# A change to a kernel

A Trainium2 kernel in Tile. Each change is traced through the code before it is run; then its result is given, and at the end why.

## The inputs

From the reference program:

~~~python
D_MODEL = 1024
BATCH = 1
SEQ = 2048
DEPTH = 1
CHUNK = 64
POOL_WIDTH = D_MODEL // 2
POOL_GROUPS = 4
POOL_GROUP_DIM = POOL_WIDTH // POOL_GROUPS
POOL_WINDOWS = (2, 4, 8, 16)
CONV_WIDTH = D_MODEL // 2
CONV_K = 31
D_FF = 4 * D_MODEL
IN_COLS = POOL_WIDTH + 2 * CONV_WIDTH + 2 * D_MODEL
EPS = 1e-6
kernel_name = "hybrid_pool_conformer_conv_gated_block"
_drawn_inputs = setup_inputs
def setup_inputs(seed: int = 0) -> dict:
    key = jax.random.key(seed)
    ks = jax.random.split(key, 20)
    L, D = DEPTH, D_MODEL
    nrm = lambda k, shape, fan_in: jax.random.normal(k, shape, jnp.float32) * (fan_in ** -0.5)
    gain = lambda k, shape: 1.0 + 0.05 * jax.random.normal(k, shape, jnp.float32)
    return {
        "x": jax.random.normal(ks[0], (BATCH, SEQ, D), jnp.float32),
        "norm_mix_pre": gain(ks[1], (L, D)),
        "w_in": nrm(ks[2], (L, D, IN_COLS), D),
        "pool_w": nrm(ks[3], (L, POOL_GROUPS, POOL_GROUP_DIM, POOL_GROUP_DIM), POOL_GROUP_DIM),
        "pool_scale": gain(ks[4], (L, POOL_WIDTH)),
        "w_pool_out": nrm(ks[5], (L, POOL_WIDTH, D), POOL_WIDTH),
        "conv_w": nrm(ks[6], (L, CONV_K, CONV_WIDTH), CONV_K),
        "conv_b": 0.02 * jax.random.normal(ks[7], (L, CONV_WIDTH), jnp.float32),
        "conv_ln_g": gain(ks[8], (L, CONV_WIDTH)),
        "conv_ln_b": 0.02 * jax.random.normal(ks[9], (L, CONV_WIDTH), jnp.float32),
        "w_conv_out": nrm(ks[10], (L, CONV_WIDTH, D), CONV_WIDTH),
        "w_o": nrm(ks[11], (L, D, D), D),
        "norm_mix_post": gain(ks[12], (L, D)),
        "norm_mlp_pre": gain(ks[13], (L, D)),
        "w_up": nrm(ks[14], (L, D, D_FF), D),
        "w_down": nrm(ks[15], (L, D_FF, D), D_FF),
        "norm_mlp_post": gain(ks[16], (L, D)),
    }
def setup_inputs(seed=0):
    import zlib
    import numpy as np
    out = dict(_drawn_inputs(seed))
    spreads = {}
    factors = {'conv_b': 3.583, 'conv_ln_b': 6.818}
    for name, (base, spread) in spreads.items():
        noise = np.random.default_rng([zlib.crc32(name.encode()), seed]).standard_normal(out[name].shape)
        drawn = base * np.exp(spread * noise) if base else spread * noise
        out[name] = __import__('jax').numpy.asarray(drawn.astype(out[name].dtype))
    for name, factor in factors.items():
        out[name] = (out[name] * factor).astype(out[name].dtype)
    return out
~~~

## The kernel

This version passes the check below. Parts that the changes do not touch are left out, as marked.

~~~python
from contextlib import ExitStack, contextmanager, nullcontext
import concourse.bass as bass
import concourse.tile as tile
from concourse import mybir
from concourse._compat import with_exitstack
from concourse.masks import make_identity
F32 = mybir.dt.float32
F32R = mybir.dt.float32r
I32 = mybir.dt.int32
AF = mybir.ActivationFunctionType
ALU = mybir.AluOpType
NOSYNC = mybir.DependencyInfo(mybir.DependencyClass.NoSync, mybir.DependencyReason.SCHED_ONLY)
P = 128
D = 1024
SEQ = 2048
T = 512
TB = 1024
NB = SEQ // TB
DC = D // P
CPS = DC // 2
# ... lines 21 to 23 left out
DFF = 4096
SLABS = DFF // D
# ... lines 26 to 28 left out
AHEAD = 260
# ... lines 30 to 45 left out
START = ((0, 1), (0, 2), (1, 2), (1, 1), (0, 5), (0, 6), (0, 3), (0, 7))
START += ((1, 6), (0, 4), (1, 5), (1, 7), (1, 3), (1, 4))
ORDER = (1, 2, 6, 5, 7, 3, 4)
# ... lines 49 to 65 left out
):
    nc = tc.nc
    def pool(name, bufs, stack=ctx, **kw):
# ... lines 69 to 74 left out
    p_ws = pool("pws", 2)
# ... lines 76 to 83 left out
    def mk(pl, tag, dt=F32, shape=(P, TB)):
        return pl.tile(list(shape), dt, tag=tag, name=nm(tag))
    def dram(tag, shape=(P, TB), dt=F32):
        return p_dram.tile(list(shape), dt, tag=nm(tag), name=nm(tag))
# ... lines 88 to 91 left out
    def add(o, a, b):
        return nc.vector.tensor_tensor(o, a, b, op=ALU.add)
    def sub(o, a, b):
        return nc.vector.tensor_tensor(o, a, b, op=ALU.subtract)
    def mul(o, a, b):
        return nc.vector.tensor_tensor(o, a, b, op=ALU.mult)
    def load(o, src):
        return nc.sync.dma_start(o, src)
    def aside(o, src):
        return nc.gpsimd.dma_start(o, src)
# ... lines 102 to 104 left out
    def mark(i):
        marks[i.ins.engine] = i.ins
        return i
    def ordered(i):
        to = marks.get(mybir.EngineType.PE)
        if to is not None:
            tc.add_manual_dep(i.ins, to.name, NOSYNC, reason="main line")
# ... lines 112 to 126 left out
    def behind():
        traced = nc.cur_bb.bb.instructions
        last, at = traced[-1], dict(marks)
        yield
        start = next(k for k in reversed(range(len(traced))) if traced[k] is last) + 1
        for i in traced[start:]:
            to = at.get(i.engine, at.get(mybir.EngineType.PE))
            if to is not None:
                tc.add_manual_dep(i, to.name, NOSYNC, reason="background")
# ... lines 136 to 159 left out
    fd, lod = {}, {}
    def col(i):
        return cst[:, i : i + 1]
    def split(src, pl, tag):
        hi = mk(pl, tag, F32R)
        lo = mk(pl, tag, F32R)
        nc.scalar.copy(hi, src)
        sub(lo, src, f32(hi))
        return hi, lo
    def split_w(src, n=TB, low=None, home=None):
        hi = mk(*(home or (p_wh, "wh")), F32R)
        lo = mk(*(home or (p_wl, "wl")), F32R)
        nc.scalar.copy(hi[:, :n], src[:, :n])
        if low is None:
            sub(lo[:, :n], src[:, :n], f32(hi[:, :n]))
        else:
            load(f32(lo), low)
        return hi, lo
    ahead = [AHEAD]
    def load_w(src, key):
        with tc.high_priority(offset=ahead[0]):
            raw = mk(p_wr, "wr")
            load(raw, src)
            known = kept.get((key, "low"))
# ... lines 184 to 203 left out
    def matmuls(ps, w, at, rhs, start=True, stop=True, main=True):
# ... lines 205 to 223 left out
    def product(ps, w, cells, start=True, stop=True):
# ... lines 225 to 233 left out
    def weight_parts(src, key, b, keep, raw):
        s = {}
        def get(q):
            if q not in raw:
                raw[q] = mk(p_wr, "wr")
                load(raw[q], src[q])
            return raw[q]
# ... lines 241 to 265 left out
        def part(i):
# ... lines 267 to 286 left out
    def token_parts(ops, raw, pl, tag, tmp, order=(1, 2, 5, 6, 3, 7, 4)):
# ... lines 288 to 298 left out
        t1, t2 = {}, {}
        def first(j):
# ... lines 301 to 305 left out
        of = {
            1: lambda j: raw(*B[0][j]),
            2: lambda j: raw(*B[2][j]),
            5: first,
            6: second,
            8: lambda j: raw(*B[1][j]),
# ... lines 312 to 375 left out
    class Plain:
# ... lines 377 to 380 left out
        def get(self, q):
            self.raw[q] = mk(p_wr, "wr")
            load(self.raw[q], self.src[q])
        def part(self, job):
# ... lines 385 to 439 left out
    def run_first(o, p, bg, dve):
        jobs = [(o, (m, 1, k)) for m in (0, 1) for k in (0, 1)]
# ... lines 442 to 449 left out
    def run_octets(octets, bg, left=None, soon=3):
        jobs = [(octets[k], i) for k, i in START]
# ... lines 452 to 458 left out
    G = T // P
    def small(tag, n, dt=F32):
        return mk(p_sm, tag, dt, (P, 2 * G))[:, :n]
    def root_acc(st, ss, inv_n, at=0, start=None, stop=True):
# ... lines 463 to 469 left out
    def idle(n, tile, to=None):
        for k in range(n):
# ... lines 472 to 475 left out
            if to is not None and k == 0:
                tc.add_manual_dep(i, to.name, NOSYNC, reason="in order")
# ... lines 478 to 549 left out
        for i, part in enumerate((yh, yl)):
# ... lines 551 to 584 left out
        with tc.high_priority(offset=URGENT):
            return spread_pe(spread_dve(root_dve(st), tmp))
    def spread_steps(y, tmp, lag, got):
        halves = range(y.shape[1] // G)
# ... lines 589 to 599 left out
        def add(self, src, scale=1.0, own=False):
            sq = src if own else mk(*self.tmp)
            nc.scalar.activation(sq, src, AF.Square, scale=scale)
            if self.ss is None:
                self.ss = sq
            else:
                add(self.ss, self.ss, sq)
# ... lines 607 to 614 left out
    early = ExitStack()
# ... lines 616 to 619 left out
    BIG, TR = (p_big, "big"), (p_tr, "tr")
    W = HALO + TB
    def tr(dt=F32):
# ... lines 623 to 636 left out
        def get(c, t):
            if (c, t) not in kept:
                kept[c, t] = make(c, t)
            return kept[c, t]
        return get
    def load_x(b, x, keys=ORDER_X):
        for c, t in keys:
            x[c, t] = mk(*BIG)
# ... lines 645 to 647 left out
    def first_half(o):
        with tc.high_priority(offset=URGENT):
# ... lines 650 to 659 left out
    class FirstNorm:
        def __init__(self, t, r):
            self.t, self.r = t, r[:, t * T : (t + 1) * T]
        def squares(self):
            sq = Squares(TR)
# ... lines 665 to 690 left out
    def first_parts(ops, cells):
        for k in (0, 1):
            ops["u", k] = []
            for j in (0, 1):
                c = 2 * k + j
                hi, lo = mk(*BIG, F32R), mk(*BIG, F32R)
                with tc.high_priority(offset=URGENT):
# ... lines 698 to 704 left out
                ops["u", k].append((hi, lo))
                yield
        yield from token_parts(ops, cells, *BIG, TR, (1, 2, 8, 3, 5, 6, 7, 4))
    r_in = {}
    def in_stats(b):
        r = mk(p_ss, "r", F32, (P, W))[:, :TB]
        for t in (0, 1):
            sq = Squares(TR)
# ... lines 713 to 722 left out
            yield from inv_rms_steps([ss], inv_d, TR, 4, got)
        r_in[b] = r
    def input_parts(b, ops):
# ... lines 726 to 731 left out
        yield from token_parts(ops, lazily(make), *BIG, TR)
    def block_out(a, b):
        if b is None:
            return a
        o = tr()
        mark(add(o, a, b))
        return o
    def glu(b, parts):
        def one(u):
            sg = {}
            def sink(m, t, ps, s):
                g = block_out(ps, s)
                if m == 0:
                    sg[t] = g if s is not None else tr()
                    mark(nc.scalar.activation(sg[t], g, AF.Sigmoid))
# ... lines 747 to 758 left out
    def pool_in(b, parts):
        def sink(m, t, ps, s):
            o = block_out(ps, s)
            if o is ps:
                o = tr()
                mark(nc.scalar.copy(o, ps))
# ... lines 765 to 768 left out
    def gate(b, parts, at, to, lab, keep):
        def one(u):
            def sink(m, t, ps, s):
                g = block_out(ps, s)
                o = tr() if g is ps else g
                mark(nc.scalar.activation(o, g, AF.Sigmoid))
                store(to[b, u + 2 * m, t], o)
# ... lines 776 to 778 left out
    def conv_steps(b, groups, ahead=True):
        def get(c):
            v = window(TAPS - 1 + TB)
            load(v, vd[c][:, b * TB : b * TB + TAPS - 1 + TB])
            return v
        v = None
        for c in groups:
            if v is None:
# ... lines 787 to 811 left out
    def norm_steps(b, lag):
        yield 3 if b else 1
        sh, sl = split(sums[b], *TR)
# ... lines 815 to 830 left out
        for c in range(CC):
            if c + 2 < CC:
                prefetch(c + 2)
            sub(y[c], y[c], mu)
# ... lines 835 to 843 left out
        halves = [ss[:, t * T : (t + 1) * T] for t in (0, 1)]
        def got(t, rb):
            nc.scalar.copy(r[:, t * T : (t + 1) * T], rb)
        yield from inv_rms_steps(halves, inv_c, TR, lag, got)
# ... lines 848 to 867 left out
    def pool_weight():
# ... lines 869 to 871 left out
        sub(pw[1], raw, f32(pw[0]))
    def pool_steps(b, alone):
        def get(g):
            s, u = window(W), tr()
            load(s, ud[g][:, b * TB : b * TB + W])
            load(u, ud[g][:, HALO + b * TB : HALO + b * TB + TB])
            return s, u
        s, u = get(0)
        yield 1
        for g in range(CC):
# ... lines 882 to 900 left out
            hl = split(u, *TR)
# ... lines 902 to 913 left out
    def cell_of(d, homes):
        hi, lo = (mk(*home, F32R) for home in homes)
        load(f32(lo), d)
        return hi, lo
    def parted(hi, lo):
        nc.scalar.copy(hi, f32(lo))
        sub(lo, f32(lo), f32(hi))
        return hi, lo
    def fetch(d, b):
        with tc.high_priority(offset=60):
            cells = [cell_of(d[b, c, 0], (BIG, BIG)) for c in range(CC)]
            return [parted(*c) for c in cells]
    def fetch_spread(d, b):
        homes = [BIG] * CC + [(p_ws, "ws")] * 2 + [TR] * 2
        cells = [cell_of(d[b, c, 0], (homes[c], homes[CC + c])) for c in range(CC)]
        return [parted(*c) for c in cells]
    def half(cells, t):
        return [tuple(p[:, t * T : (t + 1) * T] for p in hl) for hl in cells]
    def ahead_by_one(keys, fetch_one, n=1):
        coming = []
        for i, k in enumerate(keys):
            while len(coming) <= n and i + len(coming) < len(keys):
                coming.append(fetch_one(keys[i + len(coming)]))
            yield k, coming.pop(0)
    def branch_a(b, mixed, bg):
        def gate_of(k):
            sg = tr()
            with tc.high_priority(offset=150) if b else nullcontext():
# ... lines 942 to 944 left out
        for (c, t), sg in ahead_by_one(keys, gate_of, 2):
# ... lines 946 to 948 left out
            for q in (0, 1):
                i = matmuls(ps[:, q * T : (q + 1) * T], w, CC * q, half(mixed, t))
            mark(i)
            flush()
            with tc.high_priority(offset=URGENT):
                mark(mul(sg, ps, sg))
            load(mad[b, c, t], sg)
            bg()
    def merge(b, bg, made=none):
        z = fetch(zd, b)
        merged = {}
        def gate_of(k):
            sg, ma = tr(), tr()
            with tc.high_priority(offset=100) if b else nullcontext():
# ... lines 963 to 966 left out
        for (c, t), (sg, ma) in ahead_by_one(keys, gate_of, 1 + b):
# ... lines 968 to 970 left out
            for q in (0, 1):
                i = matmuls(ps[:, q * T : (q + 1) * T], w, CC * q, half(z, t))
            mark(i)
            flush()
            mark(mul(sg, ps, sg))
            if b:
                merged[c, t] = mk(*BIG)
                add(merged[c, t], sg, ma)
                made(merged, {(1, 1): 2, (2, 0): 1, (2, 1): 1, (3, 0): 1}.get((c, t), 0))
            else:
                add(sg, sg, ma)
                merged[c, t] = split(sg, *BIG)
# ... lines 983 to 985 left out
    def out_proj(b, merged, halves, bg, made, early=none):
        o, x, rbs = {}, {}, {}
        chain = None
        def make(c, t):
            mul(two(o[c, t]), two(o[c, t]), per_token(rbs[t]))
            add(x[c, t], x[c, t], o[c, t])
            aside(x1d[b, c, t], x[c, t])
# ... lines 993 to 995 left out
        for ts in halves:
            sq = {t: Squares(TR) for t in ts}
            for c in range(CPS):
                ws = [load_w(w_o[c % 2, 2 * (c // 2) + i], ("wo", c, i)) for i in (0, 1)]
                for t in ts:
                    ps = psum("wo")
                    for i in (0, 1):
                        for k in (0, 1):
                            i_mm = matmuls(
                                ps[:, i * T : (i + 1) * T], ws[k], 4 * i,
# ... lines 1006 to 1008 left out
                    mark(i_mm)
                    flush()
                    o[c, t] = mk(*BIG)
# ... lines 1012 to 1014 left out
                    if (c, t) == (1, 1):
                        early()
                    if chain is not None:
                        with behind():
                            if next(chain, 0) == 0 and c >= 2:
                                made(raw, 2)
            for t in ts:
                for c in range(CPS):
                    x[c, t] = mk(*BIG)
                    aside(x[c, t], xt[b, c, t])
            def roots(ts=ts, sq=sq):
                def got(k, rb):
                    rbs[ts[k]] = rb
                with tc.high_priority(offset=URGENT):
                    ss = [sq[t].total() for t in ts]
                if ts == halves[-1]:
                    yield 1
                with tc.high_priority(offset=URGENT):
# ... lines 1033 to 1035 left out
                    next(g)
# ... lines 1037 to 1042 left out
    def merged_parts(ops, cells):
        raw = lambda c, t: cells[c, t]
        t1, t2 = {}, {}
        def minus(a, b, home=TR):
            o = mk(*home)
            sub(o, a, b)
            return o
        def part(i, j, x):
            ops.setdefault(i, []).append(split(x, *BIG))
        J = (0, 1)
        for j in J:
            part(1, j, raw(j, 0))
            yield
        for j in J:
            t1[j] = minus(raw(j, 1), raw(j, 0), BIG)
        yield
        for j in J:
            part(2, j, raw(2 + j, 0))
            yield
        for j in J:
            t2[j] = minus(raw(2 + j, 1), t1[j], BIG)
            part(6, j, t2[j])
            yield
        for j in J:
            part(7, j, minus(raw(2 + j, 1), raw(j, 1)))
            yield
        for j in J:
            part(4, j, minus(raw(2 + j, 0), t2[j]))
            yield
        for j in J:
            part(5, j, t1[j])
            yield
        for j in J:
            part(3, j, raw(2 + j, 1))
            yield
    def out_weights(u):
        src, s = w_o[u], {}
        def get(q):
            t = mk(p_wr, "wr")
            load(t, src[q])
            return t
        def source(i):
            if i == 6:
                s[1], s[2] = fo(), fo()
                add(s[1], get(2), get(3))
                sub(s[2], s[1], get(0))
# ... lines 1089 to 1091 left out
            if i == 3:
                sub(s[2], get(1), s[2])
                return s[2]
            if i == 7:
                t = mk(p_ws, "ws")
                sub(t, get(0), get(2))
# ... lines 1098 to 1100 left out
        def part(i):
            with tc.high_priority(offset=AHEAD):
                known = kept[("wo", *low[i]), "low"] if i in low else None
                return split_w(source(i), low=known)
        return part
    def out_proj_2(b, cells, made):
        o, x, rbs = {}, {}, {}
        sq = {t: Squares(TR) for t in (0, 1)}
        weight = [out_weights(u) for u in (0, 1)]
        ps, held = {}, {}
# ... lines 1111 to 1117 left out
        def hold(key, p):
            held[key] = tr()
            mark(nc.scalar.copy(held[key], p))
        def sink(c, t, p, s):
            o[c, t] = mk(*BIG)
            if s is not None:
                with tc.high_priority(offset=300):
                    mark(add(o[c, t], p, s))
# ... lines 1126 to 1128 left out
        def fetch_x(t):
            for c in range(CPS):
                x[c, t] = mk(*BIG)
                load(x[c, t], xt[b, c, t])
        def roots(t):
            def got(_, rb):
                rbs[t] = rb
            with tc.high_priority(offset=URGENT):
                st = root_pe(sq[t].total(), inv_n=inv_d)
                g = spread_steps(root_dve(st), None, 1, got)
                next(g)
# ... lines 1140 to 1143 left out
        for n, (u, i) in enumerate(WO):
# ... lines 1145 to 1154 left out
            elif i == 2:
                sink(u, 0, p, held[u, 1])
            elif i == 4:
                sink(u + 2, 0, p, None)
            elif i == 5:
# ... lines 1160 to 1170 left out
            with behind():
                for _ in range(STEPS.get((u, i), 0)):
                    next(chain, 0)
                if (u, i) in MADE:
                    made(raw, 2)
        return roots(1)
    def mlp_scale(b, buf):
        st = None
        for t in (0, 1):
# ... lines 1180 to 1190 left out
            if st is None:
# ... lines 1192 to 1206 left out
    def mlp_up(b, parts):
        def one(u):
            f, other = {}, {}
            late = (b and u >= 2) or u >= 4
            def fetch_other():
                h = u - SLABS
                for k, at in (
                    (("T3", (1, h, (0, 0))), ("T2", (1, h, "T1")), ("T4", (0, u, (0, 0))))
                    if u >= SLABS else (("T1", (0, u, (0, 0))),)
                ):
                    other[k] = fo()
                    load(other[k], fd[at])
            def sink(m, t, ps, s):
                o = tr()
                if s is not None:
                    mark(add(o, ps, s))
                    ps = o
                mark(nc.scalar.activation(o, ps, AF.Relu))
                nc.scalar.activation(o, o, AF.Square)
                f[m, t] = o
                def keep(i, cell, how=load):
                    fd[b, u, i] = dram("fd")
                    how(fd[b, u, i], cell)
                if (m, t) != (0, 1) or not late:
                    keep((m, t), o, store)
                if b and (m, t) == (0, 0):
                    for k, d in other.items():
                        if k == "T4":
                            sub(d, d, other["T2"])
                        else:
                            sub(d, o, d)
                        keep(k, d, aside)
                if len(f) == 3 and (1, 0) not in f:
                    d = tr()
                    sub(d, f[1, 1], f[0, 1])
                    keep("t3", d)
                    if late:
                        sub(f[0, 1], f[0, 1], f[0, 0])
                        keep("t1", f[0, 1])
                    if late:
# ... lines 1247 to 1249 left out
                if late and (m, t) == (1, 0):
                    h = tr()
                    sub(h, o, f["e"])
                    keep("t4", h)
            o = Octet(w_up, u, b, parts, sink, "up", "sums" if u < 2 else None)
            return then(fetch_other, o, 2 if u == 1 else 1) if b else o
        return [one(u) for u in range(2 * SLABS)]
    def chain_of(*gens):
        for g in gens:
            yield from g
    class Lane:
        def __init__(self, rate, *gens):
            self.rate, self.gens, self.credit, self.wait = rate, list(gens), 0, 0
        def __call__(self):
            if self.wait:
                self.wait -= 1
                return
            self.credit += self.rate
            while self.credit >= 1 and self.gens:
                self.credit -= 1
                n = next(self.gens[0], 0)
                if n == 0:
                    self.gens.pop(0)
                    self.credit += 1
                elif n:
                    self.wait, self.credit = n - 1, 0
        def empty(self):
            with behind():
                for g in self.gens:
                    drain(g)
            self.gens = []
    lanes = []
    def bg():
        with behind():
            for lane in lanes:
# ... lines 1285 to 1288 left out
    def empty():
        for lane in lanes:
            lane.empty()
        lanes.clear()
# ... lines 1293 to 1302 left out
    def opening():
        act = InOrder(mybir.EngineType.Activation)
        idle(20, root_psum())
        with tc.high_priority(offset=URGENT):
            halves = o1.by_halves(0, 0, 0)
            parts.step()
            next(halves)
            parts.need(("u", 0))
            drain(halves)
# ... lines 1312 to 1319 left out
        with tc.high_priority(offset=URGENT):
# ... lines 1321 to 1328 left out
        with tc.high_priority(offset=URGENT):
# ... lines 1330 to 1337 left out
        with tc.high_priority(offset=URGENT):
# ... lines 1339 to 1346 left out
        with tc.high_priority(offset=URGENT):
# ... lines 1348 to 1353 left out
        with tc.high_priority(offset=URGENT):
# ... lines 1355 to 1360 left out
    tail = Lane(1.9, conv_steps(0, (0,)))
    stats = Lane(1, in_stats(1))
    def then(f, o, at=4):
        was = o.run
        def run(i, *a):
            was(i, *a)
            if i == at:
                f()
        o.run = run
        return o
    def after_glu():
        ahead[0] = AHEAD
        lanes.append(tail)
    def more():
        pool_weight()
        tail.gens.append(chain_of(pool_steps(0, True), conv_steps(0, (1, 2, 3), False)))
        tail.rate = 3
    pi = pool_in(0, parts)[0]
    run_first(o1, then(lambda: lanes.append(stats), then(after_glu, o2, 6)), bg, dve)
    run(
        [then(more, pi)],
# ... lines 1382 to 1385 left out
    stats.empty()
# ... lines 1387 to 1389 left out
    lanes.clear()
# ... lines 1391 to 1398 left out
    rest = [marked(chain_of(*rest), "conv")]
    lanes += [Lane(4, *rest, marked(norm_steps(0, 1), "norm"))]
    def parting():
        lanes[0].rate = 2.2
    def pooling():
        lanes[0].rate = 2.8
        lanes.append(Lane(1.7, pool_steps(1, False)))
        lanes.append(Lane(1.5, behind_all(conv_steps(1, (0, 1, 2, 3)), "conv", ("windows", 1))))
    pi = pool_in(1, parts)[0]
    g1 = glu(1, parts), gate(1, parts, 3, sad, "ga", "lows")
    run(
        [then(pooling, then(parting, pi, 5))],
# ... lines 1411 to 1414 left out
    conv1 = lanes.pop()
    empty()
    conv1.rate = 0.5
    lanes.append(conv1)
# ... lines 1419 to 1421 left out
    parts = Parts(lambda ops: token_parts(ops, lambda c, t: parts.raw(c, t), *BIG, TR))
    chain = out_proj(
        0, merged, ((0,), (1,)), bg, parts.some, lambda: fetched.extend(fetch_spread(mxd, 1))
    )
    lanes.clear()
    mixed = fetched
    n = [0]
    def step():
        n[0] += 1
        if n[0] <= 3:
            with behind():
                next(chain, None)
# ... lines 1434 to 1438 left out
    conv1.gens.append(norm_steps(1, 2))
    lanes.append(conv1)
    level = {}
    def level_weights(part, n, home, third=None):
        def get(s, o, home):
            t = home()
            (load if part == 1 else aside)(t, w_down[2 * s + o, part - 1])
            return t
        def kept_as(k, t):
            level[part, k, n] = dram("level")
            aside(level[part, k, n], t)
        a21, a22 = get(n, 1, home), get(n + 2, 1, home)
        yield 1
        a11 = get(n, 0, third or home)
        if part > 1:
            yield
        add(a22, a21, a22)
        kept_as(5, a22)
        yield
        sub(a21, a11, a21)
        kept_as(7, a21)
        yield
        sub(a11, a22, a11)
        kept_as(6, a11)
        a12 = get(n + 2, 0, home)
        yield part
# ... lines 1465 to 1470 stand in the diff
    lanes.append(Lane(1, when_idle(level_weights(2, 0, window, lambda: mk(p_y, "y")), 42)))
    def faster():
        conv1.rate = 2.8
    octs = mlp_up(0, parts)
    then(faster, octs[1])
    run(octs, soon=3)
    empty()
    early.close()
    p_fo = pool("pfo", 6)
# ... lines 1480 to 1486 stand in the diff
            yield from mlp_scale(b, FO)
    wsum = {}
    def weight_down(i, s, o, home=None):
        def get(q):
            t = mk(p_wr, "wr")
            load(t, w_down[2 * s + o, q] if isinstance(q, int) else wsum[s, o])
            return t
        def joined(op, p, q):
            t = mk(p_ws, "ws")
            op(t, get(p), get(q))
            if i in (5, 6):
                wsum[s, o] = dram("wsum")
                load(wsum[s, o], t)
            return t
        with tc.high_priority(offset=AHEAD):
            if i == 5:
                return split_w(joined(add, 2, 3))
            if i == 6:
# ... lines 1505 to 1519 stand in the diff
            3: ((1, 1), None),
        }[i]
        with tc.high_priority(offset=AHEAD):
            cells = []
            for j in (0, 1):
                u = 2 * s + j
                lo = mk(*home, F32R)
                t = f32(lo)
                load(t, fd[b, u, a])
                if m is not None:
                    t2 = mk(*home)
                    load(t2, fd[b, u, m])
                    (add if i == 6 else sub)(t2, t, t2)
                    t = t2
                    if i == 6:
                        t4 = mk(*FO)
                        load(t4, fd[b, u, (1, 0)])
                        sub(t4, t4, t)
                        fd[b, u, "t4"] = dram("fd")
                        aside(fd[b, u, "t4"], t4)
                hi = mk(*hi_home, F32R)
                nc.scalar.copy(hi, t)
                sub(lo, t, f32(hi))
                cells.append((hi, lo))
# ... lines 1544 to 1550 stand in the diff
            elif first:
                acc[o, b] = psum("down")
            product(acc[o, b], w[o], cells, start=first, stop=s == LAST)
            if s == LAST:
                last_product(i, o, b, acc[o, b])
            bg()
    c00, c01, c11, u = {}, {}, {}, {}
    def last_product(i, o, b, ps):
        k = o, b
        def taken(c):
            c[k] = mk(*BIG)
            for h, p in spans(ps):
                mark(nc.scalar.copy(c[k][:, h], p))
        def to(c, of):
            for h, p in spans(ps):
                mark(add(c[:, h], of[:, h], p))
        if i == 5:
            taken(c11)
        elif i == 6:
            u[k], c01[k] = mk(*BIG), mk(*BIG)
            to(u[k], c00[k])
            mark(add(c01[k], u[k], c11[k]))
# ... lines 1573 to 1582 stand in the diff
    class Finish:
        def __init__(self, b, t):
            self.b, self.t, self.x, self.ready = b, t, {}, {}
            self.order = (0, 1, 2, 3)
        def fetch(self, cells):
            for c in cells:
                self.x[c] = mk(*BIG)
                load(self.x[c], x1d[self.b, c, self.t])
        def squares(self, sq, c):
            y = self.ready[c]
            sq.add(y, SQ)
            gained(y, y, C_MPOST, c)
        def steps(self, lag, sooner=0, behind_total=3):
            sq = Squares(FO)
            for c in self.order:
                while c not in self.ready:
                    yield 1
                with tc.high_priority(offset=sooner):
                    self.squares(sq, c)
                yield
            with tc.high_priority(offset=sooner):
# ... lines 1604 to 1606 left out
            dg = spread_dve(root_dve(st, q2[self.b, self.t]), FO)
# ... lines 1608 to 1610 left out
            for c in self.order:
                y = self.ready[c]
# ... lines 1613 to 1615 left out
            for c in self.order:
                aside(out[self.b, c, self.t], self.ready[c])
            yield
        def first_squares(self):
            sq = Squares(FO)
            self.fetch(self.order)
            for c in self.order[:3]:
                while c not in self.ready:
# ... lines 1624 to 1628 left out
    HT = T // 2
    HG = G // 2
    def at_end(f, w, cells):
# ... lines 1632 to 1634 left out
        ps = psum("down")
        first = psum("rb")
        rbs = {}
        line = InOrder(
            mybir.EngineType.PE, mybir.EngineType.DVE, mybir.EngineType.Activation
        )
        line.last[mybir.EngineType.PE] = marks[mybir.EngineType.PE]
        def at(tile, h):
            return two(tile)[:, :, h * HT : (h + 1) * HT]
        def slab(h, s):
            rhs = [tuple(x[:, h * HT : (h + 1) * HT] for x in p) for p in cell_rhs(cells[s])]
            for q in (0, 1):
                to = h * T + q * HT
                matmuls(
                    ps[:, to : to + HT], w[s], 4 * q, rhs,
                    start=s == 0 and q == 0, stop=s == LAST, main=False,
                )
        def joined(h):
            of = ps[:, h * T : (h + 1) * T].rearrange("p (c t) -> p c t", c=2)
            add(at(y, h), at(y, h), of)
        def squared(h):
            sq = mk(*FO)[:, :T].rearrange("p (c t) -> p c t", c=2)
# ... lines 1657 to 1663 left out
        def sums(h, parts, st, start, stop):
            for n, part in enumerate(parts):
                for g in range(HG):
                    nc.tensor.matmul(
                        st[:, g : g + 1], part[:, g * P : (g + 1) * P], inv_d,
# ... lines 1669 to 1682 left out
        def times(h, c):
            m = at(f.ready[c], h)
            mul(m, m, rbs[h][:, :HT].unsqueeze(1).to_broadcast([P, 2, HT]))
        def plus(h, c):
            x = at(f.x[c], h)
            add(x, x, at(f.ready[c], h))
            load(two(out[f.b, c, f.t])[:, :, h * HT : (h + 1) * HT], x)
        with tc.high_priority(offset=URGENT):
            for s in range(SLABS):
                slab(0, s)
            joined(0)
# ... lines 1694 to 1702 left out
            f.ready[c] = y
# ... lines 1704 to 1707 left out
            joined(1)
# ... lines 1709 to 1711 left out
            idle(IDLE[0], first[:, :T])
            sq = squared(1)
            sums(1, [sq[:, 0], sq[:, 1]], st, False, True)
            idle(IDLE[1], first[:, :T])
            rbs[1] = spread_whole(root(st))
            for n in f.order[:2]:
                times(1, n)
                x = at(f.x[n], 1)
                nc.gpsimd.tensor_tensor(x, x, at(f.ready[n], 1), op=ALU.add)
                load(two(out[f.b, n, f.t])[:, :, HT:], x)
            scaled = {}
            for k, n in enumerate(f.order[2:]):
                scaled[n] = ps[:, k * T : (k + 1) * T].rearrange("p (c t) -> p c t", c=2)
                mul(
                    scaled[n], at(f.ready[n], 1),
                    rbs[1][:, :HT].unsqueeze(1).to_broadcast([P, 2, HT]),
                )
            n = f.order[2]
            x = at(f.x[n], 1)
            add(x, x, scaled[n])
            load(two(out[f.b, n, f.t])[:, :, HT:], x)
            for i, queue in enumerate((store, load)):
                x = at(f.x[c], 1)[:, i]
                add(x, x, scaled[c][:, i])
                queue(two(out[f.b, c, f.t])[:, i, HT:], x)
        line()
    fin = {(b, t): Finish(b, t) for b in range(NB) for t in (0, 1)}
# ... lines 1739 to 1745 stand in the diff
        fill["cells"] = token_cells(*FILL, FO, FO)
    def filler():
        s, i, b = FILL
        cells = fill.pop("cells")
        for o in (0, 1):
            w = weight_down(i, s, o)
            ps = psum("down")
            product(ps, w, cells)
            t = tr()
            mark(nc.scalar.copy(t, ps))
            fill[o, b] = dram("acc")
            store(fill[o, b], t)
            bg()
    LEVEL = ORDER
    def level_weight(part, p, n):
# ... lines 1761 to 1767 stand in the diff
        b, at, k = {
            1: (0, 0, cell), 2: (0, SLABS, cell), 3: (1, SLABS, cell),
            5: (1, 0, T + "1"), 6: (1, SLABS, T + "2"), 7: (1, SLABS, T + "3"),
            4: (1, SLABS, T + "4"),
        }[p]
        return fd[b, u + at, k]
    def level_loads(part, p, homes, units=range(SLABS)):
        with tc.high_priority(offset=AHEAD):
            los = [mk(*homes, F32R) for _ in units]
            for u, lo in zip(units, los):
                load(f32(lo), level_cell(part, p, u))
        return los
    def level_cells():
        def get(u, which):
            b, v = {22: (1, u + SLABS), 12: (1, u), 11: (0, u), 21: (0, u + SLABS)}[which]
            t = mk(*(BIG if u % 2 else FO))
            aside(t, fd[b, v, (1, 0)])
            return t
        def kept_as(k, v, t):
            fd[1, v, k] = dram("fd")
            aside(fd[1, v, k], t)
        NEED = (22, 12, 11, 21)
        here = {}
        for k in NEED:
            here[k] = get(0, k)
            yield
        for u in range(SLABS):
            there = {}
            for k in NEED:
                if u + 1 < SLABS:
                    there[k] = get(u + 1, k)
                if k == 22:
                    t = mk(*(BIG if u % 2 else FO))
                    sub(t, here[22], here[12])
                    kept_as("V3", u + SLABS, t)
                elif k == 12:
                    sub(here[12], here[12], here[11])
                    kept_as("V1", u, here[12])
                elif k == 11:
                    sub(here[22], here[22], here[12])
                    kept_as("V2", u + SLABS, here[22])
                else:
                    sub(here[21], here[21], here[22])
# ... lines 1811 to 1816 stand in the diff
    sums_of, taken_of = {}, {}
    def level_product(p, w, cells):
        a = {1: "x", 2: "z", 6: "x", 7: "x", 4: "x", 5: "y", 3: "y"}[p]
        if p in (1, 2, 5):
            sums_of[a] = psum("down")
        ps = sums_of[a]
        for n in (0, 1):
            product(
                ps, w[n], cells[2 * n : 2 * n + 2],
                start=p in (1, 2, 5) and n == 0, stop=p in (2, 4, 3) and n == 1,
            )
            if n == 0:
                bg()
        with tc.high_priority(offset=AHEAD):
            if p in (1, 5, 6, 4):
                o = taken_of[p] = mk(*BIG)
                mark(nc.scalar.copy(o, ps))
                if p == 4:
                    c00[1, 0] = o
            else:
                of, k = {2: (1, (0, 0)), 7: (5, (1, 1)), 3: (6, (0, 1))}[p]
# ... lines 1838 to 1844 stand in the diff
        ps = sums_of[a]
        product(
            ps, w, cells, start=p in (1, 2, 5) and n == 0, stop=p in (2, 4, 3) and n == 1
# ... lines 1848 to 1857 stand in the diff
    def made(whole, n):
        cells.update(whole)
        for _ in range(n):
            merged.step()
    cells.update(merge(1, none, made))
    parts = Parts(lambda ops: token_parts(ops, lambda c, t: parts.raw(c, t), *BIG, TR))
    chain = out_proj_2(1, merged, parts.some)
# ... lines 1865 to 1871 stand in the diff
    then(lambda: got.append(level_parts(got.pop(0), 40)), octs[-1], 7)
    run(octs, soon=2)
    empty()
    coming = got
    w = [level_weight(1, LEVEL[0], k) for k in (0, 1)]
    here, coming = coming[0], coming[1:]
    for n, p in enumerate(LEVEL):
        with behind():
            if n + 1 < len(LEVEL):
                following = [level_weight(1, LEVEL[n + 1], k) for k in (0, 1)]
                there = level_parts(coming.pop(0))
            else:
                following = [weight_down(jobs[0][1], jobs[0][0], o) for o in (0, 1)]
            if n + 2 < len(LEVEL):
                coming.append(level_loads(1, LEVEL[n + 2], (BIG, TR, BIG, TR, BIG)[n]))
            else:
# ... lines 1888 to 1951 stand in the diff
    lanes.append(Lane(2, fin[1, 0].first_squares()))
    for n, (s, i, b) in enumerate(END):
        if n == 0:
            acc[0, b] = psum("down")
        end.append(coming.pop(0))
        product(acc[0, b], weight_down(i, s, 0), end[n], start=n == 0, stop=s == LAST)
        if n + 2 < SLABS:
            coming.append(token_cells(*END[n + 2]))
        w = [weight_down(i, n, 1, BIG)] if n == 0 else w + [weight_down(i, n, 1, BIG)]
        if s == LAST:
            last_product(i, 0, b, acc[0, b])
        bg()
    empty()
    at_end(fin[1, 0], w, end)
def kernel(**inputs):
    import numpy as np
    import concourse.bacc as bacc
    from concourse.bass_utils import run_bass_kernel_spmd
    g = {k: np.asarray(a)[0] for k, a in inputs.items()}
# ... lines 1971 to 2002 left out
    up_octs = [(4 * s + e, 4 * s + 2 + e) for s in range(SLABS) for e in (0, 1)]
    arrays = {
# ... lines 2005 to 2011 left out
        "w_down": np.concatenate([octets(w, ((0, 2), (1, 3))) for w in g["w_down"].reshape(4, D, D)]),
        "params": params,
    }
    arrays = {k: np.ascontiguousarray(a) for k, a in arrays.items()}
    nc = bacc.Bacc("TRN2", target_bir_lowering=False, num_devices=1, dynamic_dma_scratch_size=1024)
    args = [nc.dram_tensor(k, a.shape, F32, kind="ExternalInput").ap() for k, a in arrays.items()]
    args.append(nc.dram_tensor("out", (NB, CPS, 2, P, TB), F32, kind="ExternalOutput").ap())
# ... lines 2019 to 2023 left out
~~~

## The check

Each version is built for the chip and then run in the instruction-level simulator with its race detector on. The run must end, and the outputs must be finite and agree with the reference within bounds. A version can fail by a data race, a semaphore race, a deadlock, NaN or inf, wrong values, a read of memory that it has not written, or a refusal by the build. The simulator fills memory that was never written with NaN and refuses most reads of bytes that still belong to an earlier tile. Tile gives a tile its slot at its first write; tiles of one tag take their slots in the order in which the code first writes them, while other ready work may be reordered; a deadlock over slots is found when the kernel is built.

## Change 1, to the kernel above

~~~diff
--- before.py
+++ after.py
@@ -1465,6 +1465,40 @@
         sub(a12, a12, a11)
         kept_as(3, a12)
         yield
+    def level_weights_7(n):
+        def get(s, o):
+            t, w = fo(), fo()
+            aside(t, w_down[2 * s + o, 0])
+            aside(w, w_down[2 * s + o, 2])
+            return t, w
+        def kept_as(k, t):
+            level[7, k, n] = dram("level")
+            aside(level[7, k, n], t)
+        a21, w = get(n, 1)
+        yield
+        sub(a21, a21, w)
+        a22, s5 = get(n + 2, 1)
+        yield
+        sub(a22, a22, s5)
+        kept_as(4, a22)
+        add(s5, a21, a22)
+        kept_as(5, s5)
+        a11, s6 = get(n, 0)
+        yield
+        sub(a11, a11, s6)
+        kept_as(1, a11)
+        sub(s6, s5, a11)
+        kept_as(6, s6)
+        yield
+        sub(a21, a11, a21)
+        kept_as(7, a21)
+        a12, s3 = get(n + 2, 0)
+        yield
+        sub(a12, a12, s3)
+        kept_as(2, a12)
+        sub(s3, a12, s6)
+        kept_as(3, s3)
+        yield
     def when_idle(gen, n):
         yield n
         yield from gen
@@ -1480,7 +1514,7 @@
     def fo(dt=F32):
         return mk(p_fo, "fo", dt)
     LAST = SLABS - 1
-    SHARED, ALONE = (5, 6, 3, 7), (4,)
+    SHARED, ALONE = (5, 6, 3), (4,)
     FO = (p_fo, "fo")
     def scales():
         for b in range(NB):
@@ -1505,15 +1539,10 @@
                 return split_w(joined(sub, "sum", 0))
             if i == 3:
                 return split_w(joined(sub, 1, "sum"))
-            if i == 7:
-                return split_w(joined(sub, 0, 2))
-            return split_w(get({1: 0, 2: 1, 4: 3}[i]), home=home)
+            return split_w(get(3), home=home)
     def token_cells(s, i, b, home=TR, hi_home=BIG):
         ready = s >= 2 or (b and s)
         a, m = {
-            7: ("t3", None),
-            1: ((0, 0), None),
-            2: ((1, 0), None),
             6: ("t2", None) if ready else ("t3", (0, 0)),
             4: ("t4", None),
             5: ("t1", None) if ready else ((0, 1), (0, 0)),
@@ -1544,7 +1573,7 @@
         return cells
     acc = {}
     def down_product(s, i, b, w, cells):
-        first = s == 0 or (s, i, b) == (1, *FILL[1:])
+        first = s == 0
         for o in (0, 1):
             if first and i in SHARED and o and b:
                 acc[o, b] = (root_psum(), root_psum())
@@ -1573,10 +1602,6 @@
         elif i == 3:
             to(c01[k], c01[k])
             fin[b, 1].ready[o] = c01[k]
-        elif i == 7:
-            to(u[k], u[k])
-            mark(add(c11[k], c11[k], u[k]))
-            fin[b, 1].ready[o + 2] = c11[k]
         else:
             to(u[k], u[k])
             fin[b, 0].ready[o + 2] = u[k]
@@ -1739,7 +1764,7 @@
     jobs = [(s, i, b) for i in SHARED for s in range(SLABS) for b in range(NB)]
     jobs += [(s, i, b) for b in range(NB) for i in ALONE for s in range(SLABS)]
     END = jobs[-SLABS:]
-    FILL = (0, SHARED[-1], 0)
+    FILL = (2, ALONE[0], 0)
     jobs.remove(FILL)
     fill = {}
     def fill_cells():
@@ -1761,7 +1786,8 @@
         with tc.high_priority(offset=AHEAD):
             t = mk(p_wr, "wr")
             o = {1: 2 * n, 2: 2 * (n + 2), 4: 2 * (n + 2) + 1}.get(p)
-            load(t, level[part, p, n] if o is None else w_down[o, part - 1])
+            known = (part, p, n) in level
+            load(t, level[part, p, n] if known else w_down[o, part - 1])
             return split_w(t)
     def level_cell(part, p, u):
         cell, T = {1: ((0, 0), "T"), 2: ((1, 0), "V")}[part]
@@ -1811,6 +1837,35 @@
                     kept_as("V4", u + SLABS, here[21])
                 yield
             here = there
+    formed = {}
+    def level_formed(p, n):
+        units = (2 * n, 2 * n + 1)
+        def get(b, u, home=TR):
+            t = mk(*home)
+            load(t, fd[b, u, "t3"])
+            return t
+        if p in (5, 7):
+            return [formed.pop((p, u)) for u in units]
+        made = []
+        with tc.high_priority(offset=AHEAD):
+            for u in units:
+                if p in (1, 2, 3):
+                    b, at = {1: (0, 0), 2: (0, SLABS), 3: (1, SLABS)}[p]
+                    x = get(b, u + at)
+                elif p == 4:
+                    x, t = get(0, u + SLABS), mk(*FO)
+                    load(t, fd[1, u + SLABS, "W2"])
+                    sub(x, x, t)
+                else:
+                    t3, t1, x = get(1, u), get(0, u, FO), get(1, u + SLABS, (p_ws, "ws"))
+                    sub(t1, t3, t1)
+                    sub(t3, x, t3)
+                    sub(x, x, t1)
+                    fd[1, u + SLABS, "W2"] = o = dram("fd")
+                    aside(o, x)
+                    formed[5, u], formed[7, u] = t1, t3
+                made.append(x)
+        return made
     def level_parts(los, sooner=AHEAD):
         with tc.high_priority(offset=sooner):
             return [parted(mk(*BIG, F32R), lo) for lo in los]
@@ -1838,7 +1893,7 @@
                 c00[k] = taken_of[of]
                 mark(add(c00[k], ps, c00[k]))
         bg()
-    def level_half(p, n, w, cells):
+    def level_half(part, p, n, w, cells):
         a = {1: "x", 2: "z", 6: "x", 7: "x", 4: "x", 5: "y", 3: "y"}[p]
         if p in (1, 2, 5) and n == 0:
             sums_of[a] = psum("down")
@@ -1848,10 +1903,15 @@
         )
         if n:
             k = {1: (0, 0), 2: (0, 0), 6: (0, 1), 3: (0, 1), 5: (1, 1), 7: (1, 1), 4: (1, 0)}[p]
+            c = {2: c00, 7: u}[part]
             with tc.high_priority(offset=AHEAD):
-                mark(add(c00[k], c00[k], ps))
+                mark(add(c[k], c[k], ps))
             if p in (2, 3, 7, 4):
-                fin[k[1], 0].ready[k[0]] = c00[k]
+                if part == 2:
+                    fin[k[1], 0].ready[k[0]] = c00[k]
+                else:
+                    mark(add(c11[k], c11[k], u[k]))
+                    fin[k[1], 1].ready[k[0] + 2] = c11[k]
         bg()
     cells = {}
     merged = Parts(lambda ops: merged_parts(ops, cells))
@@ -1865,7 +1925,7 @@
     lanes += [Lane(1, chain)]
     filler()
     octs = mlp_up(1, parts)
-    then(lambda: lanes.extend([Lane(1, chain_of(level_weights(1, 0, fo), level_weights(1, 1, fo), scales()))]), octs[1], 1)
+    then(lambda: lanes.extend([Lane(1.2, chain_of(level_weights(1, 0, fo), level_weights(1, 1, fo), level_weights_7(0), level_weights_7(1), scales()))]), octs[1], 1)
     got = []
     then(lambda: got.append(level_loads(1, LEVEL[0], BIG)), octs[-1], 5)
     then(lambda: got.append(level_loads(1, LEVEL[1], BIG)), octs[-1], 3)
@@ -1888,64 +1948,88 @@
                 coming.append(token_cells(*jobs[n + 2 - len(LEVEL)], BIG))
         level_product(p, w, here)
         w, here = following, there
-    HALVES = [(p, n) for p in LEVEL for n in (0, 1)]
-    at = next(n for n, job in enumerate(jobs) if job[1] in ALONE)
-    PREPARE = (0, 3, 0)
-    items = jobs[:at] + HALVES + jobs[at:]
+    def halves(part):
+        return [("half", part, p, n) for p in LEVEL for n in (0, 1)]
+    early = [job for job in jobs if job[1] in (5, 6)]
+    late = [job for job in jobs if job[1] == 3]
+    items = early + halves(7) + late + halves(2) + [job for job in jobs if job[1] in ALONE]
+    starts = len(early), len(early) + 2 * len(LEVEL) + len(late)
+    ends = [at + 2 * len(LEVEL) for at in starts]
+    PREPARE = late[0]
     loads, split_of, weights = {}, {}, {}
+    def is_half(n):
+        return n < len(items) and len(items[n]) == 4
     def loads_at(n):
         if n < len(items) and n not in loads:
             loads[n] = True
-            if len(items[n]) == 3:
+            if not is_half(n):
                 split_of[n] = token_cells(*items[n], BIG if n < 4 else TR)
+            elif items[n][1] == 7:
+                loads[n] = level_formed(*items[n][2:])
             else:
-                p, h = items[n]
-                loads[n] = level_loads(2, p, BIG if n % 4 < 2 else TR, range(2 * h, 2 * h + 2))
+                part, p, h = items[n][1:]
+                home = BIG if n % 4 < 2 else TR
+                loads[n] = level_loads(part, p, home, range(2 * h, 2 * h + 2))
     def parts_at(n):
-        if n < len(items) and len(items[n]) == 2 and n not in split_of:
-            split_of[n] = level_parts(loads[n])
+        if is_half(n) and n not in split_of:
+            if items[n][1] == 7:
+                with tc.high_priority(offset=AHEAD):
+                    split_of[n] = [split(x, *BIG) for x in loads[n]]
+            else:
+                split_of[n] = level_parts(loads[n])
+    def weight_at(n):
+        if is_half(n) and n not in weights:
+            weights[n] = level_weight(*items[n][1:])
+    def sums_at(n):
+        for k in range(n, n + 8):
+            if is_half(k) and items[k][1:3] == (7, 6):
+                loads_at(k)
     for n in range(len(coming)):
         loads[n], split_of[n] = True, coming[n]
     for n, item in enumerate(items[:-SLABS]):
-        if len(item) == 2:
-            p, h = item
-            if n == at:
+        if is_half(n):
+            if n == starts[1]:
+                empty()
                 lanes += [Lane(2, fin[0, 1].steps(2), fin[1, 1].steps(2, 0, 6))]
             w = weights.pop(n)
             here = split_of.pop(n)
             with behind():
                 for k in (n + 1, n + 2):
-                    if k not in weights and k < at + len(HALVES):
-                        weights[k] = level_weight(2, *items[k])
+                    weight_at(k)
                 for k in range(n + 1, n + 5):
-                    if k < at + len(HALVES) + 1:
+                    if is_half(k) or k in ends:
                         loads_at(k)
+                sums_at(n)
                 for k in (n + 1, n + 2):
                     parts_at(k)
-            level_half(p, h, w, here)
+            level_half(*item[1:], w, here)
             continue
         s, i, b = item
-        if item == (1, 3, 0):
+        if item == PREPARE:
+            lanes.append(Lane(1.2, chain_of(level_weights(2, 1, fo), level_cells())))
+        if (s, i, b) == (0, ALONE[0], 0):
             for o in (0, 1):
                 t = fo()
                 load(t, fill[o, 0])
                 add(u[o, 0], u[o, 0], t)
-        if item == PREPARE:
-            lanes.append(Lane(1.2, chain_of(level_weights(2, 1, fo), level_cells())))
-        if (s, i, b) == (0, ALONE[0], 0):
             lanes.append(Lane(3, fin[0, 0].steps(2, 150)))
-        if n and (i in ALONE or b == 0 or (s, i) == FILL[:2]):
+        if n and (i in ALONE or b == 0):
             w = [weight_down(i, s, o) for o in (0, 1)]
         here = split_of.pop(n)
         with behind() if n < 8 else nullcontext():
             for k in (n + 1, n + 2):
-                loads_at(k)
-            if at - 2 <= n < at:
-                loads_at(n + 3)
-            if n + 1 == at:
-                parts_at(at)
-                parts_at(at + 1)
-                weights[at] = level_weight(2, *items[at])
+                if not is_half(k):
+                    loads_at(k)
+            for at in starts:
+                if at - 2 <= n < at:
+                    for k in range(at, n + 4):
+                        loads_at(k)
+                if n + 1 == at:
+                    parts_at(at)
+                    parts_at(at + 1)
+                    weight_at(at)
+            if n > 8:
+                sums_at(n)
         down_product(s, i, b, w, here)
     coming = [split_of[n] for n in range(len(items) - SLABS, len(items)) if n in split_of]
     end = []
~~~

### Trace

1. Hunks in order.
 - `level_weights_7(n)`: new generator, "fo" tiles, `w_down` cells 0 and 2, writes `level[7, 1..7, n]`.
 - `SHARED, ALONE = (5, 6, 3), (4,)`: product 7 leaves the job list.
 - `weight_down` and `token_cells`: branches for 7, 1 and 2 go.
 - `first = s == 0`; the `i == 7` branch of `last_product` goes.
 - `FILL = (2, ALONE[0], 0)`, formerly product 7 of slab 0.
 - `level_weight`: chooses by `(part, p, n) in level`.
 - `level_formed(p, n)`: new token operands for product 7, tags TR, FO and "ws", DRAM key "W2".
 - `level_half` takes `part`; part 7 adds into `u`, then `c11`.
 - Lane rate 1.2 with two `level_weights_7`.
 - Main loop: items are products 5 and 6, halves(7), product 3, halves(2), product 4; new `sums_at`, `empty()` and fill placement.

2. Is the weight algebra of part 7 right? The removed code used `joined(sub, 0, 2)`, so each block is D = q0 - q2. The generator makes key 4 = a22, 5 = a21 + a22, 1 = a11, 6 = s5 - a11, 7 = a11 - a21, 2 = a12, 3 = a12 - s6. `level_weights` has the same combinations for 5, 7, 6 and 3, and `level_weight` takes a11, a12 and a22 raw for 1, 2 and 4. The sets agree.

3. Is every part 7 key present when `level_weight` looks? A miss would index `w_down[o, 6]`. The lane carrying the generators is added in `octs[1]`, and `run(octs, soon=2)` is followed by `empty()`, which drains every generator. All seven keys for n = 0, 1 exist. For part 2 only 5, 7, 6, 3 are kept by printed lines, so 1, 2, 4 read `w_down`, as before.

4. Token algebra. For p = 6: `sub(t1, t3, t1)` gives T1 = B12 - B11, `sub(t3, x, t3)` gives T3 = B22 - B12, `sub(x, x, t1)` gives T2 = B22 - T1. p = 4 gives B21 - W2. These match T1..T4 in `mlp_up`. "t3" is kept there for every u, and "W2" is set while p = 6 is formed, before p = 4 asks for it.

5. Accumulation. `u` is c00 + P6 after item 15, with c00 holding only part 1, since part 2 now follows. Part 7 adds x at p = 1 and z at p = 2 into (0,0), then `add(c11[k], c11[k], u[k])`. This equals the removed `to(u[k], u[k])` and `add(c11[k], c11[k], u[k])`. The pairs (0,1), (1,1), (1,0) finish at p = 3, 7, 4, where `ready` is set. The sums come out right.

6. Fill. FILL = (2, 4, 0) reads `fd[0, 4, "t4"]` and `fd[0, 5, "t4"]`; with b = 0, `late` holds for u >= 4, so `keep("t4", h)` has written both. The remaining b = 0 jobs of product 4 are s = 0, 1, 3, so `first = s == 0` starts the bank and s = 3 stops it. The add of `fill[o, 0]` into `u[o, 0]` comes after part 7 and before product 4. That closes.

7. Does `empty()` at `starts[1]` give halves(2) its operands? The early `loads_at` calls there reach (1,0), (1,1), (2,0), which read plain `(1, 0)` cells of b = 0. "V2" is first wanted in the loop after `empty()`. Closed.

8. Indices for the slot question. `early` has 2 x 4 x 2 = 16 jobs: product 5 at 0 to 7, product 6 at 8 to 15. `starts[0]` = 16. LEVEL is (1, 2, 6, 5, 7, 3, 4), so halves(7) run 16..29 and `("half", 7, 6, 0)` stands at 20, `("half", 7, 6, 1)` at 21.

9. When is item 20 formed? `sums_at(n)` runs for n > 8 over `range(n, n + 8)`. At n = 12 the last k is 19. At n = 13 it is 20, whose `items[k][1:3]` is (7, 6), so `loads_at(20)` calls `level_formed(6, 0)`. For u = 0 and u = 1 it runs `get(1, u + SLABS, (p_ws, "ws"))`. That first-writes two "ws" tiles.

10. How many "ws" slots exist? `p_ws = pool("pws", 2)`: two. How long do the two x tiles live? They go into `made`, hence `loads[20]`, and are read last by `split(x, *BIG)` in `parts_at(20)`. That is called for k = n + 2 in the half branch, at n = 18. Until that split has executed, both slots are held.

11. Who wants "ws" in between? n = 14 is (3, 6, 0), with b == 0, so `w = [weight_down(i, s, o) for o in (0, 1)]` runs. For i = 6 it goes through `split_w(joined(sub, "sum", 0))`, and `joined` does `t = mk(p_ws, "ws")`. These two tiles come third and fourth after the x tiles, so in tag order they must wait for x of item 20 to be released. Item 21 at n = 14 adds two more behind them.

12. Can the split of item 20 run before product 14? It writes `hi` and `lo` in BIG. Between n = 14 and that split the code first-writes other BIG tiles: at n = 14, s == LAST, so `last_product` does `u[k], c01[k] = mk(*BIG), mk(*BIG)` and `to(u[k], c00[k])`, which adds the PSUM of product 14. Tiles of one tag are first written in code order, so item 20's `hi` comes after `u[0, 0]`, whatever the bufs of BIG, whose line is left out.

13. The cycle: weight of item 14 waits for a "ws" slot; that slot waits for the split of item 20; the split's BIG tile waits for `u[0, 0]` to be first written; `u[0, 0]` waits for product 14; product 14 waits for the weight of item 14. Could priority break it? `high_priority` moves ready work, but does not change the order within a tag. Could the weight be written ahead of x? Its mk and write are in iteration 14, after `sums_at(13)`. No line opens the ring.

14. Remaining places. The "fo" tag (6 slots) now also serves `level_weights_7` beside `fetch_other` in the octets; the exact interleaving depends on left-out lines, so it is not counted. PSUM use in halves(7) is three "down" tiles x, z, y, no more than the three "down" accumulators a shared product holds.

15. Weighing: the arithmetic, keys and DRAM sources close. The slot ring over "ws" and BIG is independent of schedule and is met while the kernel is built, before any value can be computed. The forecast is a deadlock over tile slots at build time, first at the weight of job (3, 6, 0).

Verdict before the run: it deadlocks (chance of passing: 6 in 100).

### Result

The version deadlocked.

~~~text
DeadlockException: Deadlock detected!
Tile ws_2957_13842 (needed by I-13847, InstTensorTensor from kernel.py::95) is waiting for a slot of tag 'ws' of pool 'pws' (bufs=2); all of that tag's slots are held by ws_2949_13776, ws_2954_13787.
Tile wr_2999_13972 (needed by I-13973, InstDMACopy from kernel.py::99) is waiting for a slot of tag 'wr' of pool 'pwr' (bufs=4); all of that tag's slots are held by wr_2958_13843, wr_2959_13845, wr_2965_13855, wr_2966_13857.
Tile tr_2974_13872 (needed by I-13873, InstDMACopy from kernel.py::99) is waiting for a slot of tag 'tr' of pool 'ptr' (bufs=9); all of that tag's slots are held by tr_2939_13704, tr_2941_13709, tr_2943_13762, tr_2945_13767, tr_2947_13772, tr_2952_13783, tr_2971_13866, tr_2972_13868, tr_2973_13870.
If the tiles on a line above must be live at the same time, raise bufs= for their tag or give some of them another tag.
  line 2103, in kernel: with tile.TileContext(nc) as tc:
~~~

## Trying a fix

Steps 9 to 13 found this ring. In the message, `ws_2957_13842` is the weight tile of job (3, 6, 0), and holders `ws_2949_13776` and `ws_2954_13787` are item 20's x tiles. The repair must write these after that weight's "ws" tiles, which a shorter look-ahead in `sums_at` does.

~~~diff
--- before.py
+++ after.py
@@ -1982,5 +1982,5 @@
             weights[n] = level_weight(*items[n][1:])
     def sums_at(n):
-        for k in range(n, n + 8):
+        for k in range(n, n + 7):
             if is_half(k) and items[k][1:3] == (7, 6):
                 loads_at(k)
~~~

Item 20 is now formed at n = 14 after both weights, item 21 at n = 15. Item 21's x tiles wait only for item 20's split, and no half asks for "ws". In "tr", items 16 and 17 now precede the four held t3 tiles, and products 14 and 15 and the splits free the rest. BIG's count rests on a left-out line, and the instructions that the drain at `starts[1]` adds were never run; these, with the error bounds, are the remaining risks. Chance of passing: 77 in 100.

The patched version passed the check.

The pass confirms that the ring over "ws" is gone and that the part left open, BIG's count behind a left-out line, sufficed in that build; the patched version was not run on a chip. The patch cures the fault and keeps the whole change, giving up one item of look-ahead. "Wait only for item 20's split" is too narrow: `aside(o, x)` reads item 20's x tiles too. "Must" is too strict: a home for the x tiles in another tag would also take them out of the "ws" order.

## Why change 1 failed

The check's own rule decides: slots of a tag are given in the order in which the code first writes its tiles, and a slot is held until its tile's last use. Before the change, the halves kept their token operands in BIG and TR. In the printed lines of the main loop "ws" served the `joined` tiles alone, each released within its own weight's preparation.

On a chip. The build stops while the instructions are being ordered, so no program exists and nothing reaches a chip.

The trace in hindsight. Steps 9 to 13 decided it and hold. The BIG link of steps 12 and 13 follows from printed lines, though the message names no BIG tile; the patch leaves the order in BIG as it was and passes, which agrees with it, although the patch moves the "tr" and "fo" tiles of items 20 and 21 as well as their "ws" tiles.

Step 14 left the "fo" interleaving open because of left-out lines. The patched version keeps those "fo" lines and passes, so no deadlock arises there in that build. Its pass also supports steps 2 to 7 on weights, tokens, sums, the fill and the drain, as far as the simulator goes.

To carry over. When a prefetch moves operands into a small tag that later products also use, find the iteration of its first write and of its last use. Then check whether any product traced between the two needs more slots of that tag than are left free, and whether the last use itself must wait for that product, by data, by the tile order of another tag or by an added edge.
